# A change to a kernel

A Trainium2 kernel in Tile. Each change is traced through the code before it is run; then its result is given, and at the end why.

## The reference

~~~python
import math
import jax, jax.numpy as jnp
from jax import lax
import numpy as np
D_MODEL = 1024
BATCH = 1
SEQ = 1024
DEPTH = 1
HG_HEADS = 4
HG_DK = 128
HG_DV = 128
HG_WIDTH = HG_HEADS * HG_DK
HG_CHUNK = 64
DA_HEADS = 4
DA_DQK = 64
DA_DV = 2 * DA_DQK
DA_WIDTH = DA_HEADS * DA_DV
DA_QBLOCK = 128
ALIBI_MAX_BIAS = 8.0
D_FF = ((8 * D_MODEL // 3 + 255) // 256) * 256
N_BRANCH = 2
EPS = 1e-6
IN_SIZES = (HG_HEADS * HG_DK, HG_HEADS * HG_DK, HG_HEADS * HG_DV, HG_HEADS * HG_DV,
            DA_HEADS * 2 * DA_DQK, DA_HEADS * 2 * DA_DQK, DA_HEADS * DA_DV,
            N_BRANCH * D_MODEL)
D_IN = sum(IN_SIZES)
kernel_name = "hybrid_hgrn2_diffattn_gated_block"
def _split_points():
    return tuple(int(v) for v in np.cumsum(np.array(IN_SIZES))[:-1])
def rmsnorm(x, gain):
    xf = x.astype(jnp.float32)
    y = xf * lax.rsqrt(jnp.mean(xf * xf, axis=-1, keepdims=True) + EPS)
    return (y * gain.astype(jnp.float32)).astype(x.dtype)
def hgrn2_mix(q_raw, f_raw, i_raw, g_raw, lb, out_gain):
    B, S, _ = q_raw.shape
    f32 = jnp.float32
    lb = lb.astype(f32)
    z = f_raw.astype(f32)
    log_f = jnp.logaddexp(jnp.log(lb), jnp.log1p(-lb) + jax.nn.log_sigmoid(z))
    k = (1.0 - lb) * jax.nn.sigmoid(-z)
    q = jax.nn.silu(q_raw.astype(f32))
    v = i_raw.astype(f32)
    n = S // HG_CHUNK
    def to_chunks(t, d):
        return t.reshape(B, n, HG_CHUNK, HG_HEADS, d).transpose(1, 0, 3, 2, 4)
    causal = jnp.tril(jnp.ones((HG_CHUNK, HG_CHUNK), dtype=bool))
    def step(state, xs):
        qc, kc, vc, lfc = xs
        b = jnp.cumsum(lfc, axis=-2)
        rel = b[..., :, None, :] - b[..., None, :, :]
        decay = jnp.exp(jnp.where(causal[:, :, None], rel, -jnp.inf))
        scores = jnp.einsum('bhtd,bhtsd,bhsd->bhts', qc, decay, kc)
        o = jnp.einsum('bhts,bhse->bhte', scores, vc) + jnp.einsum('bhtd,bhde->bhte', qc * jnp.exp(b), state)
        b_last = b[..., -1:, :]
        new_state = jnp.exp(b_last[..., 0, :])[..., None] * state + jnp.einsum(
            'bhsd,bhse->bhde', kc * jnp.exp(b_last - b), vc)
        return new_state, o
    s0 = jnp.zeros((B, HG_HEADS, HG_DK, HG_DV), f32)
    _, o = lax.scan(step, s0, (to_chunks(q, HG_DK), to_chunks(k, HG_DK),
                               to_chunks(v, HG_DV), to_chunks(log_f, HG_DK)))
    o = o.transpose(1, 0, 3, 2, 4).reshape(B, S, HG_HEADS, HG_DV)
    g = jax.nn.silu(g_raw.astype(f32)).reshape(B, S, HG_HEADS, HG_DV)
    o = rmsnorm(o, out_gain) * g
    return o.reshape(B, S, HG_HEADS * HG_DV).astype(q_raw.dtype)
def diff_attention(q_raw, k_raw, v_raw, lam, lam_init, subln_gain):
    B, S, _ = q_raw.shape
    f32 = jnp.float32
    q = q_raw.reshape(B, S, DA_HEADS, 2, DA_DQK).transpose(0, 2, 3, 1, 4)
    k = k_raw.reshape(B, S, DA_HEADS, 2, DA_DQK).transpose(0, 2, 3, 1, 4)
    v = v_raw.reshape(B, S, DA_HEADS, DA_DV).transpose(0, 2, 1, 3)
    nb = S // DA_QBLOCK
    qb = q.reshape(B, DA_HEADS, 2, nb, DA_QBLOCK, DA_DQK).transpose(3, 0, 1, 2, 4, 5)
    slopes = jnp.exp2(-ALIBI_MAX_BIAS / DA_HEADS * jnp.arange(1, DA_HEADS + 1, dtype=f32))
    key_pos = jnp.arange(S)
    scale = 1.0 / math.sqrt(DA_DQK)
    def block(args):
        qblk, idx = args
        s = jnp.einsum('bhcqd,bhckd->bhcqk', qblk, k).astype(f32) * scale
        dist = (idx * DA_QBLOCK + jnp.arange(DA_QBLOCK))[:, None] - key_pos[None, :]
        alibi = slopes[:, None, None] * dist.astype(f32)[None]
        s = jnp.where(dist >= 0, s - alibi[None, :, None], -jnp.inf)
        p = jax.nn.softmax(s, axis=-1)
        p = p[:, :, 0] - lam * p[:, :, 1]
        return jnp.einsum('bhqk,bhke->bhqe', p.astype(v.dtype), v)
    o = lax.map(block, (qb, jnp.arange(nb)))
    o = o.transpose(1, 0, 3, 2, 4).reshape(B, S, DA_HEADS, DA_DV)
    o = rmsnorm(o, subln_gain) * (1.0 - lam_init)
    return o.reshape(B, S, DA_WIDTH).astype(q_raw.dtype)
def setup_inputs(seed: int = 0) -> dict:
    key = jax.random.key(seed)
    ks = jax.random.split(key, 20)
    nrm = jax.random.normal
    def w(k, shape, fan_in):
        return nrm(k, shape, jnp.float32) * fan_in ** -0.5
    def gain(k, shape):
        return 1.0 + 0.02 * nrm(k, shape, jnp.float32)
    return {
        "x": nrm(ks[0], (BATCH, SEQ, D_MODEL), jnp.float32),
        "lower_bounds": 0.1 * nrm(ks[1], (DEPTH, HG_WIDTH), jnp.float32),
        "norm_mix_pre": gain(ks[2], (DEPTH, D_MODEL)),
        "norm_mix_post": gain(ks[3], (DEPTH, D_MODEL)),
        "norm_ffn_pre": gain(ks[4], (DEPTH, D_MODEL)),
        "norm_ffn_post": gain(ks[5], (DEPTH, D_MODEL)),
        "w_in": w(ks[6], (DEPTH, D_MODEL, D_IN), D_MODEL),
        "hg_out_norm": gain(ks[7], (DEPTH, HG_DV)),
        "da_subln": gain(ks[8], (DEPTH, DA_DV)),
        "lambda_q1": 0.1 * nrm(ks[9], (DEPTH, DA_DQK), jnp.float32),
        "lambda_k1": 0.1 * nrm(ks[10], (DEPTH, DA_DQK), jnp.float32),
        "lambda_q2": 0.1 * nrm(ks[11], (DEPTH, DA_DQK), jnp.float32),
        "lambda_k2": 0.1 * nrm(ks[12], (DEPTH, DA_DQK), jnp.float32),
        "w_up_a": w(ks[13], (DEPTH, HG_WIDTH, D_MODEL), HG_WIDTH),
        "w_up_b": w(ks[14], (DEPTH, DA_WIDTH, D_MODEL), DA_WIDTH),
        "w_out": w(ks[15], (DEPTH, D_MODEL, D_MODEL), D_MODEL),
        "w_ffn_gate": w(ks[16], (DEPTH, D_MODEL, D_FF), D_MODEL),
        "w_ffn_up": w(ks[17], (DEPTH, D_MODEL, D_FF), D_MODEL),
        "w_ffn_down": w(ks[18], (DEPTH, D_FF, D_MODEL), D_FF),
    }
def reference(x, lower_bounds, norm_mix_pre, norm_mix_post, norm_ffn_pre, norm_ffn_post,
              w_in, hg_out_norm, da_subln, lambda_q1, lambda_k1, lambda_q2, lambda_k2,
              w_up_a, w_up_b, w_out, w_ffn_gate, w_ffn_up, w_ffn_down):
    f32 = jnp.float32
    lb_all = jnp.cumsum(jax.nn.softmax(lower_bounds.astype(f32), axis=0), axis=0)
    lb_all = lb_all - lb_all[0:1]
    split_pts = _split_points()
    for l in range(DEPTH):
        h = rmsnorm(x, norm_mix_pre[l])
        proj = jnp.einsum('bsd,de->bse', h, w_in[l])
        q_a, f_a, i_a, g_a, q_b, k_b, v_b, gate_raw = jnp.split(proj, split_pts, axis=-1)
        y_a = hgrn2_mix(q_a, f_a, i_a, g_a, lb_all[l], hg_out_norm[l])
        lam_init = 0.8 - 0.6 * math.exp(-0.3 * l)
        lam = (jnp.exp(jnp.sum(lambda_q1[l].astype(f32) * lambda_k1[l].astype(f32)))
               - jnp.exp(jnp.sum(lambda_q2[l].astype(f32) * lambda_k2[l].astype(f32))) + lam_init)
        y_b = diff_attention(q_b, k_b, v_b, lam, lam_init, da_subln[l])
        gate_a, gate_b = jnp.split(jax.nn.sigmoid(gate_raw), N_BRANCH, axis=-1)
        merged = (gate_a * jnp.einsum('bsc,cd->bsd', y_a, w_up_a[l])
                  + gate_b * jnp.einsum('bsc,cd->bsd', y_b, w_up_b[l]))
        mix = jnp.einsum('bsd,de->bse', merged, w_out[l])
        x = x + rmsnorm(mix, norm_mix_post[l])
        h = rmsnorm(x, norm_ffn_pre[l])
        ff = jax.nn.silu(jnp.einsum('bsd,df->bsf', h, w_ffn_gate[l])) * jnp.einsum('bsd,df->bsf', h, w_ffn_up[l])
        ff = jnp.einsum('bsf,fd->bsd', ff, w_ffn_down[l])
        x = x + rmsnorm(ff, norm_ffn_post[l])
    return x
_drawn_inputs = setup_inputs
def setup_inputs(seed=0):
    import zlib
    import numpy as np
    out = dict(_drawn_inputs(seed))
    spreads = {}
    factors = {'norm_mix_post': 3.636,
     'norm_ffn_pre': 3.454,
     'norm_ffn_post': 16.277,
     'hg_out_norm': 16.819,
     'da_subln': 12.644,
     'lambda_q1': 5.228,
     'lambda_k1': 8.0,
     'lambda_q2': 8.0,
     'lambda_k2': 8.0}
    for name, (base, spread) in spreads.items():
        noise = np.random.default_rng([zlib.crc32(name.encode()), seed]).standard_normal(out[name].shape)
        drawn = base * np.exp(spread * noise) if base else spread * noise
        out[name] = __import__('jax').numpy.asarray(drawn.astype(out[name].dtype))
    for name, factor in factors.items():
        out[name] = (out[name] * factor).astype(out[name].dtype)
    return out
~~~

## The kernel

This version passes the check below. Parts that the changes do not touch are left out, as marked.

~~~python
import math
from contextlib import ExitStack
from functools import partial
from itertools import chain
import concourse.bass as bass
import concourse.tile as tile
from concourse import mybir
from concourse._compat import with_exitstack
from concourse.masks import make_identity
F32 = mybir.dt.float32
F32R = mybir.dt.float32r
U8 = mybir.dt.uint8
AF = mybir.ActivationFunctionType
ALU = mybir.AluOpType
P = 128
S = 1024
D = 1024
KT = D // P
HALF = 512
NH = 4
DEPTH = 1
D_FF = 2816
NF = D_FF // P
EPS = 1e-6
LAM_INIT = 0.8 - 0.6 * math.exp(-0.3 * 0)
SLOPES = [2.0 ** (-8.0 / NH * (h + 1)) for h in range(NH)]
GATES = (1, 2, 3, 4, 6)
HG_RATIO = (0.9, 1.5, 0.9, 1.2)
AT_RATIO = (1.1, 0.85, 1.0, 1.0)
WARM = 13
ORDER = (1, 5, 6, 2, 7, 3, 4)
DOWN_ORDER = (1, 5, 6, 3, 7, 2, 4)
AHEAD = 3
WO_AHEAD = 2
LAG = 4
EARLY = 4
CHUNKS = 4
PAIRS = 2 * CHUNKS
ROWS = range(2 * PAIRS, NF)
STEPS = (2, 8, 32)
ON_DVE = (0, 1, 4)
NMASK = 1 + 3 * len(STEPS)
HG_YIELD = (3, 2, 3)
V_PRE, V_HG, V_DA, V_LB = 0, 8, 9, 10
NVEC = 10 + 4
@with_exitstack
def block_kernel(ctx, tc, xT, x_nat, vecs, gains, lams, masks, m0, w_proj, w_v, w_up, w_out, w_gu, w_down, out):
    nc = tc.nc
    pe, dve, act, pool, sp = nc.tensor, nc.vector, nc.scalar, nc.gpsimd, nc.sync
    const = ctx.enter_context(tc.tile_pool(name="const", bufs=1))
    small = ctx.enter_context(tc.tile_pool(name="small", bufs=3))
    ctx.enter_context(tc.tile_pool(name="pad", bufs=1, side="right")).tile([P, 8], F32, name="pad")
    old = ctx.enter_context(ExitStack())
    wp = old.enter_context(tc.tile_pool(name="wp", bufs=3, side="right"))
    hts = ctx.enter_context(ExitStack())
    actp = hts.enter_context(tc.tile_pool(name="actp", bufs=16, side="right"))
    mix = ctx.enter_context(ExitStack())
    gwp = mix.enter_context(tc.tile_pool(name="gwp", bufs=2, side="right"))
    smx = mix.enter_context(tc.tile_pool(name="smx", bufs=1, side="right"))
    att = ctx.enter_context(ExitStack())
    dram = ctx.enter_context(tc.tile_pool(name="dram", bufs=1, space=bass.MemoryType.DRAM))
    psg = ctx.enter_context(tc.tile_pool(name="psg", bufs=4, space=bass.MemoryType.PSUM))
    psm = ctx.enter_context(tc.tile_pool(name="psm", bufs=4, space=bass.MemoryType.PSUM))
    def gbank():
        return psg.tile([P, HALF], F32, name="gbank")
    def mbank():
        return psm.tile([P, HALF], F32, name="mbank")
    ident = const.tile([P, P], F32, name="ident")
    make_identity(nc, ident)
    ones = const.tile([P, P], F32, name="ones")
    dve.memset(ones, 1.0)
    ones_r = const.tile([P, P], F32R, name="ones_r")
    dve.tensor_copy(out=ones_r, in_=ones)
    mhalf = const.tile([P, 8], F32, name="mhalf")
    pool.memset(mhalf, -0.5)
    eps = const.tile([P, 1], F32, name="eps")
    dve.memset(eps, EPS)
    warm = mbank()
    for _ in range(WARM):
        pe.matmul(warm[:, :P], lhsT=ones, rhs=ones, start=True, stop=True)
    vec = const.tile([P, NVEC], F32, name="vec")
    sp.dma_start(out=vec, in_=vecs)
    mask = const.tile([P, NMASK, 64], U8, name="mask")
    lamv = gwp.tile([P, S], F32, name="gw")[:, :256].rearrange("p (n c) -> p n c", n=4)
    plan, raws, ws, used, hi_copies, pows = [], [], [], [0], [], []
    def fetch_w(n):
        while len(raws) < min(n, len(plan)):
            raw = wp.tile([P, 1024], F32, name="w_raw")
            sp.dma_start(out=raw, in_=plan[len(raws)])
            raws.append(raw)
    def split_w(n):
        fetch_w(n)
        while len(ws) < min(n, len(plan)):
            raw = raws[len(ws)]
            hi = wp.tile([P, 1024], F32R, name="w_hi")
            hi_copies.append(act.copy(out=hi, in_=raw))
            lo = wp.tile([P, 1024], F32R, name="w_lo")
            (dve if len(ws) in ON_DVE else pool).tensor_tensor(out=lo, in0=raw, in1=hi.bitcast(F32), op=ALU.subtract)
            ws.append((hi, lo))
    def next_w():
        i = used[0]
        used[0] += 1
        split_w(i + 2)
        fetch_w(i + 3)
        return [t.rearrange("p (k c) -> p k c", c=P) for t in ws[i]]
    def after(later, earlier, reason):
        dep = mybir.DependencyInfo(mybir.DependencyClass.NoSync, mybir.DependencyReason.DATA)
        tc.add_manual_dep(later.ins, earlier.ins.name, dep, reason=reason)
    def run(gen):
        for _ in gen:
            pass
    def weave(main, filler, ratio=1.0):
        owed = 0.0
        for weight in main:
            owed += weight * ratio
            while owed >= 1.0:
                owed -= 1.0
                next(filler, None)
    def products(banks, w, kts, rhs, first=True, last=True):
        hi, lo = w
        n = len(kts)
        for i, (kw, ka) in enumerate(kts):
            for b, ps in banks:
                pe.matmul(ps, lhsT=hi[:, kw, :], rhs=rhs(ka, b, 0), start=first and i == 0, stop=False)
                pe.matmul(ps, lhsT=hi[:, kw, :], rhs=rhs(ka, b, 1), start=False, stop=False)
            for b, ps in banks:
                pe.matmul(ps, lhsT=lo[:, kw, :], rhs=rhs(ka, b, 0), start=False, stop=last and i == n - 1)
    def rsqrt_mean(out, ss, count):
        w = ss.shape[-1]
        ms = small.tile([P, 8], F32, name="ms")
        dve.tensor_scalar(out=ms[:, :w], in0=ss, scalar1=1.0 / count, scalar2=EPS, op0=ALU.mult, op1=ALU.add)
        pows.append(pool.tensor_tensor(out=out, in0=ms[:, :w], in1=mhalf[:, :w], op=ALU.pow))
    def column_rstd(sqs, nt, out_nat, out_bc):
        exact = nt >= 4
        ps = mbank()
        for t in range(nt):
            for i, sq in enumerate(sqs):
                pe.matmul(ps[:, t:t + 1], lhsT=sq[:, t * P:(t + 1) * P], rhs=ones[:, 0:1],
                          start=i == 0, stop=i == len(sqs) - 1)
        yield 1
        rsqrt_mean(out_nat, ps[:, :nt], float(D))
        yield 0
        parts = [out_nat]
        if exact:
            hi = small.tile([P, 8], F32R, name="rhi")
            lo = small.tile([P, 8], F32, name="rlo")
            dve.tensor_copy(out=hi[:, :nt], in_=out_nat)
            dve.tensor_tensor(out=lo[:, :nt], in0=out_nat, in1=hi.bitcast(F32)[:, :nt], op=ALU.subtract)
            parts = [hi.bitcast(F32), lo]
        for b in range(0, nt, 4):
            w = min(4, nt - b)
            dgs = []
            for i, r in enumerate(parts):
                dg = smx.tile([P, 4, P], F32R if exact else F32, name=f"diag{i}", bufs=1)
# ... lines 155 to 159 left out
                )
                dgs.append(dg)
            yield 2
            pb = mbank()
            for i, dg in enumerate(dgs):
                pe.matmul(pb[:, :w * P], lhsT=ones_r if exact else ones, rhs=dg[:, :w, :].rearrange("p a b -> p (a b)"),
                          start=i == 0, stop=i == len(dgs) - 1)
            act.copy(out=out_bc[:, b * P:(b + w) * P], in_=pb[:, :w * P])
    plan += [w_proj[4], w_proj[0], w_v[0], w_v[1]]
    for h in range(NH):
        plan.append(w_proj[8 + h])
        if h + 1 < NH:
            plan += [w_proj[5 + h], w_proj[1 + h]]
        if h == 1:
            plan += [w_v[2], w_v[3]]
    gates = list(range(16))
    n_gates = [[], [], [], [], []]
    for h, n in enumerate(GATES):
        n_gates[h] = [gates.pop(0) for _ in range(n)]
    plan += [w_v[4], w_v[5]] + [w_proj[20 + i] for i in n_gates[0]]
    plan += [w_proj[12], w_proj[16]]
    for h in range(NH):
        plan.append(w_proj[20 + n_gates[h + 1][0]])
        if h == 0:
            plan += [w_v[6], w_v[7]]
        plan += [w_proj[20 + i] for i in n_gates[h + 1][1:]]
        if h + 1 < NH:
            plan += [w_proj[13 + h], w_proj[17 + h]]
    plan += [w_up[j] for j in range(KT)]
    def hrhs(kt, n, part):
        return hT[kt][n][:, part, :]
    proj_kts = [(k, k) for k in range(KT)]
    def project(idx, sink, bank=gbank):
        w = next_w()
        banks = [(n, bank()) for n in range(2)]
        for k in range(KT):
            products(banks, w, [(k, k)], hrhs, first=k == 0, last=k == KT - 1)
            if k == KT - 1:
                sink([ps for _, ps in banks])
            yield
    def values(pair, sink):
        pw = [next_w() for _ in range(2)]
        v = vp.tile([P, 8, 256], F32, name="v")
        sink(v)
        for t in range(8):
            ps = gbank()
            n, o = divmod(t * P, HALF)
            for kt in range(KT):
                hi, lo = (a.rearrange("p k c -> p (k c)").rearrange("p (k c) -> p k c", c=256)
                          for a in pw[kt // 4])
                a = hT[kt][n][:, :, o:o + P]
                pe.matmul(ps[:, :256], lhsT=a[:, 0, :], rhs=hi[:, kt % 4, :], start=kt == 0, stop=False)
                pe.matmul(ps[:, :256], lhsT=a[:, 0, :], rhs=lo[:, kt % 4, :], start=False, stop=False)
                pe.matmul(ps[:, :256], lhsT=a[:, 1, :], rhs=hi[:, kt % 4, :], start=False, stop=kt == KT - 1)
                if kt == 3:
                    yield
            act.activation(out=v[:, t, :], in_=ps[:, :256], func=AF.Copy, scale=rstd_n[:, t:t + 1])
            yield
    hT = [[None] * 2 for _ in range(KT)]
    rstd_n = const.tile([P, 8], F32, name="rstd_n")
    rstd_b = mix.enter_context(tc.tile_pool(name="rsp", bufs=1, side="right")).tile([P, S], F32, name="rstd_b")
    alibi = mix.enter_context(tc.tile_pool(name="alp", bufs=1, side="right")).tile([P, S], F32, name="alibi")
    vp = att.enter_context(tc.tile_pool(name="vp", bufs=2))
    vs = {}
    with tc.tile_pool(name="start", bufs=2) as start:
        sqs = start.tile([P, S], F32, name="sqs", bufs=1)
        xrs = []
        for kt in range(KT):
            if kt < 2:
                fetch_w(kt + 1)
            xr = start.tile([P, S], F32, name="xr", bufs=KT)
            sp.dma_start(out=xr, in_=xT[kt * P:(kt + 1) * P, :])
            xrs.append(xr)
            if kt == 0:
                split_w(1)
            elif kt == 1:
                split_w(2)
            g = vec[:, V_PRE + kt:V_PRE + kt + 1]
            for n in range(2):
                cs = slice(n * HALF, (n + 1) * HALF)
                t = actp.tile([P, 2, HALF], F32R, name="act")
                hT[kt][n] = t
                h_last = act.activation(out=t[:, 0, :], in_=xr[:, cs], func=AF.Copy, scale=g)
                l_last = dve.scalar_tensor_tensor(out=t[:, 1, :], in0=xr[:, cs], scalar=g,
                                                  in1=t.bitcast(F32)[:, 0, :], op0=ALU.mult, op1=ALU.subtract)
        fetch_w(3)
        sp.dma_start(out=lamv, in_=lams)
        f0_banks, q0_banks = [], []
        f0 = project(4, f0_banks.append)
        q0 = project(0, q0_banks.append, mbank)
        v0 = values(0, partial(vs.__setitem__, 0))
        for kt in range(KT):
            next(f0)
            next(q0)
            sq = sqs if kt == 0 else start.tile([P, S], F32, name="sq", bufs=3)
            after(act.activation(out=sq, in_=xrs[kt], func=AF.Square), h_last, "the squares follow the splits")
            if kt:
                after(dve.tensor_tensor(out=sqs, in0=sqs, in1=sq, op=ALU.add), l_last, "the squares follow the splits")
        run(f0)
        run(q0)
        next(v0)
        weave(column_rstd([sqs], 8, rstd_n, rstd_b), chain(["first"], v0))
    lb = const.tile([P, NH], F32, name="lb")
    om = const.tile([P, NH], F32, name="om")
    lbw = vec[:, V_LB:V_LB + NH]
    le = small.tile([P, NH], F32, name="le")
    lr = small.tile([P, NH], F32, name="lr")
    dve.tensor_tensor(out=le, in0=lbw, in1=lbw, op=ALU.subtract)
    act.activation(out=le, in_=le, func=AF.Exp)
    dve.reciprocal(out=lr, in_=le)
    dve.tensor_tensor(out=le, in0=le, in1=lr, op=ALU.mult)
    dve.tensor_tensor(out=lb, in0=le, in1=le, op=ALU.subtract)
    dve.tensor_scalar(out=om, in0=lb, scalar1=-1.0, scalar2=1.0, op0=ALU.mult, op1=ALU.add)
    dots = small.tile([P, 2], F32, name="dots")
    lprod = smx.tile([P, 2, 64], F32, name="lprod", bufs=1)
    dve.tensor_tensor(out=lprod, in0=lamv[:, 0::2, :], in1=lamv[:, 1::2, :], op=ALU.mult)
    dve.tensor_reduce(out=dots, in_=lprod, op=ALU.add, axis=mybir.AxisListType.X)
    act.activation(out=dots, in_=dots, func=AF.Exp)
    neglam = const.tile([P, 1], F32, name="neglam")
    dve.tensor_tensor(out=neglam, in0=dots[:, 1:2], in1=dots[:, 0:1], op=ALU.subtract)
    dve.tensor_scalar(out=neglam, in0=neglam, scalar1=-LAM_INIT, scalar2=None, op0=ALU.add)
    gda = const.tile([P, 1], F32, name="gda")
    dve.tensor_scalar(out=gda, in0=vec[:, V_DA:V_DA + 1], scalar1=1.0 - LAM_INIT, scalar2=None, op0=ALU.mult)
    def evac(out, banks, scale=None):
        for n, ps in enumerate(banks):
            cs = slice(n * HALF, (n + 1) * HALF)
            if scale is None:
                dve.tensor_tensor(out=out[:, cs], in0=ps, in1=rstd_b[:, cs], op=ALU.mult)
            else:
                dve.scalar_tensor_tensor(out=out[:, cs], in0=ps, scalar=scale, in1=rstd_b[:, cs],
                                         op0=ALU.mult, op1=ALU.mult)
    y_dram = [dram.tile([P, S], F32, name=f"y{i}") for i in range(8)]
    g_dram = [dram.tile([P, S], F32, name=f"g{i}") for i in range(16)]
    hgx = ExitStack()
    hg = hgx.enter_context(tc.tile_pool(name="hg", bufs=12))
    gp = hgx.enter_context(tc.tile_pool(name="gp", bufs=2))
    def work():
        return hg.tile([P, S], F32, name="hgw")
    def heads_out(o8, gate, gain, row):
        y = work() if gate is not None else at.tile([P, S], F32, name="atw")
        for n in range(2):
            pt = mbank()
            for t in range(4):
                pe.transpose(out=pt[:, t * P:(t + 1) * P], in_=o8[:, (n * 4 + t) * P:(n * 4 + t + 1) * P],
                             identity=ident)
            cs = slice(n * HALF, (n + 1) * HALF)
            if gate is not None:
                dve.scalar_tensor_tensor(out=y[:, cs], in0=pt, scalar=gain, in1=gate[:, cs],
                                         op0=ALU.mult, op1=ALU.mult)
            else:
                act.activation(out=y[:, cs], in_=pt, func=AF.Copy, scale=gain)
        sp.dma_start(out=y_dram[row], in_=y)
    hx = [{} for _ in range(NH)]
    def put_f(h, banks):
        z = work()
        evac(z, banks)
        f = work()
        act.activation(out=f, in_=z, func=AF.Sigmoid)
        k = work()
        act.activation(out=k, in_=z, func=AF.Sigmoid, scale=-1.0)
        dve.tensor_scalar(out=f, in0=f, scalar1=om[:, h:h + 1], scalar2=lb[:, h:h + 1], op0=ALU.mult, op1=ALU.add)
        dve.tensor_scalar(out=k, in0=k, scalar1=om[:, h:h + 1], scalar2=None, op0=ALU.mult)
        hx[h]["f"], hx[h]["k"] = f, k
    def put_silu(h, name, banks):
        z = work()
        evac(z, banks)
        s = work()
        act.activation(out=s, in_=z, func=AF.Sigmoid)
        dve.tensor_tensor(out=s, in0=s, in1=z, op=ALU.mult)
        hx[h][name] = s
    def hgrn(h, v, vo):
# ... lines 331 to 334 left out
        def block_scores(g, put):
            for t in range(0, 8, 2):
                ps = mbank()[:, :6 * 64].rearrange("p (t i w) -> p t i w", t=2, w=64)
                for i in range(2):
                    pe.matmul(ps[:, i, :, :], lhsT=k[:, (t + i) * P:(t + i + 1) * P],
                              rhs=g[:, :, (t + i) * 64:(t + i + 1) * 64], start=True, stop=True)
                put(t, ps)
        def keep(t, data, c, mi):
            dst = sc3[:, t:t + 2, :].rearrange("p t (b two c) -> p t b two c", two=2, c=c)[:, :, :, 1, :]
            m = mask[:, mi, :].rearrange("p (b c) -> p b c", c=c)
            dve.copy_predicated(out=dst, mask=m[:, None, :, :].broadcast_to([P, 2, P // (2 * c), c]),
                                data=data.rearrange("p t (b c) -> p t b c", c=c))
        g = gp.tile([P, 3, S // 2], F32, name="g")
        q2, k2, f2 = (a.rearrange("p (b two) -> p b two", two=2) for a in (q, k, f))
        act.copy(out=g[:, 0:2, :], in_=q.rearrange("p (b two) -> p two b", two=2))
        dve.tensor_tensor(out=q, in0=q, in1=f, op=ALU.mult)
        act.copy(out=g[:, 2, :], in_=q2[:, :, 1])
        yield 1
        def put_first(t, ps):
            dve.tensor_tensor(out=sc3[:, t:t + 2, :].rearrange("p t (b two) -> p t two b", two=2),
                              in0=ps[:, :, 0:2, :], in1=ident.rearrange("p (b two) -> p two b", two=2)[:, None, :, :]
                              .broadcast_to([P, 2, 2, 64]), op=ALU.mult)
            keep(t, ps[:, :, 2, :], 1, 0)
# ... lines 358 to 364 left out
        for si, c in enumerate(STEPS):
# ... lines 366 to 368 left out
            g = gp.tile([P, 3, S // 2], F32, name="g")
# ... lines 370 to 377 left out
            def put(t, ps):
                keep(t, ps[:, :, 0, :], c, 3 * si + 1)
                keep(t, ps[:, :, 1, :], 2 * c, 3 * si + 2)
                keep(t, ps[:, :, 2, :], 2 * c, 3 * si + 3)
# ... lines 382 to 422 left out
        ss = small.tile([P, 8], F32, name="ss")
        rs = small.tile([P, 8], F32, name="rs")
        po = [mbank() for _ in range(2)]
        junk = smx.tile([P, P], F32, name="junk", bufs=2)
# ... lines 427 to 441 left out
    def aw(dt):
        return at.tile([P, S], dt, name="atw")
    ax = [{} for _ in range(NH)]
    def put_q(h, banks):
        zq = aw(F32)
        evac(zq, banks, scale=1.0 / (8.0 * SLOPES[h]))
        qs = []
        for c in range(2):
            t = aw(F32R)
            r, x = slice(c * 64, c * 64 + 64), slice(64 - c * 64, 128 - c * 64)
            act.copy(out=t[r], in_=zq[r])
            dve.tensor_tensor(out=t[x], in0=zq[r], in1=t.bitcast(F32)[r], op=ALU.subtract)
            qs.append(t)
        ax[h]["q"] = qs
# ... lines 456 to 468 left out
    def attn(h, v, vo):
        qs, ks = ax[h]["q"], ax[h]["k"]
        o = at.tile([P, S], F32, name="ato", bufs=1)
        ss = small.tile([P, 8], F32, name="ss")
        rs = small.tile([P, 8], F32, name="rs")
        st = {}
        def scores(i):
            L = (i + 1) * P
            ps_, sums = [], []
            for c in range(2):
                s = sm.tile([P, S], F32, name="s")
                mx = small.tile([P, 2], F32, name="mx")
# ... lines 481 to 492 left out
                nm = small.tile([P, 1], F32, name="nm")
# ... lines 494 to 496 left out
                sm_ = small.tile([P, 1], F32, name=f"sum{c}")
# ... lines 498 to 500 left out
            r1 = small.tile([P, 1], F32, name="r1")
            dve.reciprocal(out=r1, in_=sums[0])
            rho = small.tile([P, 1], F32, name="rho")
# ... lines 504 to 511 left out
        for i in range(8):
# ... lines 513 to 516 left out
            pT = sm.tile([P, S], F32, name="pT", bufs=1)
# ... lines 518 to 530 left out
            junk = smx.tile([P, P], F32, name="junk", bufs=2)
# ... lines 532 to 538 left out
    def gate_proj(i):
        def sink(b):
            t = gwp.tile([P, S], F32, name="gw")
            evac(t, b)
            sp.dma_start(out=g_dram[i], in_=t)
        return project(20 + i, sink)
# ... lines 545 to 547 left out
    maskf = gwp.tile([P, S], F32, name="gw")[:, :NMASK * 64].rearrange("p (l t) -> p l t", t=64)
    sp.dma_start(out=maskf, in_=masks)
    after(pool.tensor_copy(out=mask, in_=maskf), pows[0], "the masks are used after the statistics")
    sp.dma_start(out=alibi, in_=m0)
# ... lines 552 to 564 left out
    at = att.enter_context(tc.tile_pool(name="at", bufs=10, reuse_waits="tile"))
    sm = att.enter_context(tc.tile_pool(name="sm", bufs=4, reuse_waits="tile"))
    run(project(12, partial(put_q, 0)))
    run(project(16, partial(put_k, 0)))
    def split(dst, src, eng=pool):
        copied = act.copy(out=dst[:, 0], in_=src)
        eng.tensor_tensor(out=dst[:, 1], in0=src, in1=dst.bitcast(F32)[:, 0], op=ALU.subtract)
        return copied
    slots = []
    def more_slots(n, side="left"):
        slots.append(ctx.enter_context(tc.tile_pool(name=f"slots{len(slots)}", bufs=n, side=side, reuse_waits="tile")))
    def slot(p):
        return slots[p].tile([P, 4 * S], F32, name="slot")
    def cuts(s, width, lo=0, hi=4 * S):
        return [s[:, o:o + width] for o in range(lo, hi, width)]
    def two(a):
        return a.bitcast(F32R).rearrange("p (two c) -> p two c", two=2)
    class Ring:
        def __init__(self, parts):
            self.parts, self.i = list(parts), 0
        def take(self):
            self.i += 1
            return self.parts[(self.i - 1) % len(self.parts)]
    class Cutter:
        def __init__(self, width, pools):
            self.width, self.parts, self.pools = width, [], Ring(pools)
        def take(self):
            if not self.parts:
                self.parts = cuts(slot(self.pools.take()), self.width)
            return self.parts.pop(0)
    yT = []
    def load_y():
        for i in range(8):
            yr = tmp.take()
            sp.dma_start(out=yr, in_=y_dram[i])
            row = []
            for n in range(2):
                t = two(y_cut.take())
                split(t, yr[:, n * HALF:(n + 1) * HALF], dve)
                row.append(t)
                yield
            yT.append(row)
# ... lines 607 to 633 left out
    def put_wo(eng):
        raw = tmp.take()
        sp.dma_start(out=raw, in_=w_out[len(wo)])
        t = two(w_cut.take())
        act.copy(out=t[:, 0], in_=raw)
        lo = eng.tensor_tensor(out=t[:, 1], in0=raw, in1=t.bitcast(F32)[:, 0], op=ALU.subtract)
        if len(wo) >= WO_AHEAD and eng is dve:
            after(lo, m_last, "the merged branches go first")
        wo.append(t)
    up_a = [(k, k) for k in range(4)]
    up_b = [(k, k) for k in range(4, 8)]
    mT = []
    for j in range(KT):
        w = next_w()
        gs = []
        for br in range(2):
            g = tmp.take()
            sp.dma_start(out=g, in_=g_dram[br * 8 + j])
            act.activation(out=g, in_=g, func=AF.Sigmoid)
            gs.append(g)
        for br, kts in enumerate((up_a, up_b)):
            banks = [(n, gbank()) for n in range(2)]
            products(banks, w, kts, lambda k, n, part: yT[k][n][:, part, :])
            for n, ps in banks:
                cs = slice(n * HALF, (n + 1) * HALF)
                dve.tensor_tensor(out=gs[br][:, cs], in0=gs[br][:, cs], in1=ps, op=ALU.mult)
        row = []
        for n in range(2):
            cs = slice(n * HALF, (n + 1) * HALF)
            dve.tensor_tensor(out=gs[0][:, cs], in0=gs[0][:, cs], in1=gs[1][:, cs], op=ALU.add)
            t = two(m_cuts[n].take())
            act.copy(out=t[:, 0], in_=gs[0][:, cs])
            m_last = (dve if j == KT - 1 else pool).tensor_tensor(out=t[:, 1], in0=gs[0][:, cs],
                                                                  in1=t.bitcast(F32)[:, 0], op=ALU.subtract)
            row.append(t)
        mT.append(row)
        if j >= KT - WO_AHEAD:
            put_wo(pool)
    for k in range(WO_AHEAD, KT):
        put_wo(dve if k % 2 else pool)
    old.close()
    x2_dram = [dram.tile([P, S], F32, name=f"x2_{t}") for t in range(8)]
    T = {}
    def new_T(i, p):
        T[i] = slot(p).bitcast(F32R).rearrange("p (two k c) -> p two k c", two=2, k=4)
# ... lines 679 to 681 left out
    hl_more = ctx.enter_context(tc.tile_pool(name="hl_more", bufs=2, side="right", reuse_waits="tile"))
    x_h = cuts(slot(2), S)
    x_ring, h_ring = Ring(x_h[:2]), Ring(x_h[2:])
    ag, gpost, gpre, raw0 = cuts(slot(2), S)
    for i, g in enumerate((gpost, gpre)):
        sp.dma_start(out=g, in_=gains[i])
    hf = Cutter(S, [0, 1])
    def rstd(ss):
        ms = small.tile([P, 1], F32, name="ms1")
        if ss.shape[-1] == 2:
            dve.scalar_tensor_tensor(out=ms, in0=ss[:, 0:1], scalar=ss[:, 1:2], in1=eps, op0=ALU.add, op1=ALU.add)
        else:
            dve.tensor_tensor(out=ms, in0=ss, in1=eps, op=ALU.add)
        r = small.tile([P, 1], F32, name="r1")
        pool.tensor_tensor(out=r, in0=ms, in1=mhalf[:, 0:1], op=ALU.pow)
        return r
    xs, hs, fs = {}, {}, {}
    def load_x(t):
        if t < 8:
            xs[t] = x_ring.take()
            sp.dma_start(out=xs[t], in_=x_nat[t * P:(t + 1) * P, :])
    def residual(t, banks):
        x = xs.pop(t)
        h = h_ring.take()
        ss = small.tile([P, 2], F32, name="ss2")
        for d, ps in enumerate(banks):
            cs = slice(d * HALF, (d + 1) * HALF)
            act.activation(out=h[:, cs], in_=ps, func=AF.Square, scale=1.0 / 32.0, accum_out=ss[:, d:d + 1])
            dve.tensor_tensor(out=ag[:, cs], in0=ps, in1=gpost[:, cs], op=ALU.mult)
        r = rstd(ss)
        yield
        dve.scalar_tensor_tensor(out=x, in0=ag, scalar=r, in1=x, op0=ALU.mult, op1=ALU.add)
        sp.dma_start(out=x2_dram[t], in_=x)
        s2 = small.tile([P, 1], F32, name="ss1")
        act.activation(out=ag, in_=x, func=AF.Square, scale=1.0 / 32.0, accum_out=s2)
        dve.tensor_tensor(out=h, in0=x, in1=gpre, op=ALU.mult)
        r = rstd(s2)
        for d in range(2):
            cs = slice(d * HALF, (d + 1) * HALF)
            act.activation(out=h[:, cs], in_=h[:, cs], func=AF.Copy, scale=r)
        hs[t] = h
    def four(a):
        return a.rearrange("p (k c) -> p k c", c=P)
    def put_T(i, b, src, eng):
        blk = slice(b * P, (b + 1) * P)
        t = T[i]
        act.copy(out=t[:, 0, :, blk], in_=four(src))
        eng.tensor_tensor(out=t[:, 1, :, blk], in0=four(src),
                          in1=t.bitcast(F32)[:, 0, :, blk], op=ALU.subtract)
    def transposed(t):
        h, b = hs.pop(t), t % 4
        f = fs[t] = hf.take().rearrange("p (two c) -> p two c", two=2)
        pts = []
        for g in range(2):
            pt = mbank()
            for k in range(4):
                o = (4 * g + k) * P
                pe.transpose(out=pt[:, k * P:(k + 1) * P], in_=h[:, o:o + P], identity=ident)
            pts.append(pt)
        if t < 4:
            for g, pt in enumerate(pts):
                act.copy(out=f[:, g, :], in_=pt)
                put_T(1 + g, b, f[:, g, :], dve)
            return
        a = fs[b]
        act.copy(out=f[:, 1, :], in_=pts[1])
        dve.tensor_tensor(out=f[:, 0, :], in0=pts[0], in1=a[:, 0, :], op=ALU.subtract)
        dve.tensor_tensor(out=a[:, 0, :], in0=pts[1], in1=f[:, 0, :], op=ALU.subtract)
        put_T(5, b, f[:, 0, :], dve)
        dve.tensor_tensor(out=a[:, 1, :], in0=a[:, 1, :], in1=a[:, 0, :], op=ALU.subtract)
        dve.tensor_tensor(out=f[:, 0, :], in0=f[:, 1, :], in1=pts[0], op=ALU.subtract)
    def out_mults(ps, k, t, d):
        m, w = mT[k][t // 4], wo[k]
        a, c = slice(t % 4 * P, t % 4 * P + P), slice(d * HALF, (d + 1) * HALF)
        pe.matmul(ps, lhsT=m[:, 0, a], rhs=w[:, 0, c], start=k == 0, stop=False)
        pe.matmul(ps, lhsT=m[:, 0, a], rhs=w[:, 1, c], start=False, stop=False)
        pe.matmul(ps, lhsT=m[:, 1, a], rhs=w[:, 0, c], start=False, stop=k == KT - 1)
    due = []
    def tick():
        for e in due:
            e[1] -= 1
        while due and due[0][1] <= 0:
            transposed(due.pop(0)[0])
    prep_eng = [dve]
    raw_ring, hl_ring, sum_ring = Ring([raw0]), Ring([hl_more.tile([P, S], F32, name="hl") for _ in range(2)]), Ring([])
    def load_raw(src, ring=raw_ring):
        t = ring.take()
        sp.dma_start(out=t, in_=src)
        return t
    class Unit:
        def __init__(self, src_a, src_b):
            self.src, self.raw, self.s, self.hl = (src_a, src_b), [None, None], {}, {}
        def part(self, r):
            if self.raw[r] is None:
                self.raw[r] = load_raw(self.src[r])
            return self.raw[r]
        def quarter(self, r, c):
            return self.part(r)[:, c * HALF:(c + 1) * HALF]
        def sum(self, a, b, op):
            t = sum_ring.take()
            dve.tensor_tensor(out=t, in0=a, in1=b, op=op)
            return t
        def prep(self, i):
            if i in self.hl:
                return
            q = self.quarter
            if i == 1:
                src = q(0, 0)
            elif i == 2:
                src = q(0, 1)
            elif i == 4:
                src = q(1, 1)
            elif i == 5:
                src = self.s[5] = self.sum(q(1, 0), q(1, 1), ALU.add)
            elif i == 6:
                src = self.s[6] = self.sum(self.s[5], q(0, 0), ALU.subtract)
            elif i == 7:
                src = self.sum(q(0, 0), q(1, 0), ALU.subtract)
            else:
                src = self.sum(q(0, 1), self.s[6], ALU.subtract)
            t = two(hl_ring.take())
            split(t, src, prep_eng[0])
            self.hl[i] = t
    t2_dram = [[dram.tile([P, 2, HALF], F32, name=f"t2_{p}_{i}") for i in range(8)] for p in range(NF // 2)]
    ff, ev = {}, Ring([])
    class GateUp(Unit):
        def __init__(self, f):
            super().__init__(w_gu[2 * f], w_gu[2 * f + 1])
            self.f, self.e = f, {}
        def product(self, i):
            e = self.e
            self.prep(i)
            if i in (1, 5):
                e["X" if i == 1 else "Z"] = gbank() if i == 1 else mbank()
            ps = mbank() if i == 2 else e["Z" if i in (5, 3) else "X"]
            on = i not in (1, 5, 2)
            hl, t = self.hl[i], T[i]
            for c in range(4):
                w = slice(c * P, (c + 1) * P)
                pe.matmul(ps, lhsT=hl[:, 0, w], rhs=t[:, 0, c, :], start=not on and c == 0, stop=False,
                          skip_group_check=on)
                pe.matmul(ps, lhsT=hl[:, 0, w], rhs=t[:, 1, c, :], start=False, stop=False, skip_group_check=on)
                pe.matmul(ps, lhsT=hl[:, 1, w], rhs=t[:, 0, c, :], start=False, stop=c == 3, skip_group_check=on)
            self.hl[i] = True
            if i in (1, 5, 6):
                e[i] = ev.take()
                act.copy(out=e[i], in_=ps)
            elif i == 2:
                dve.tensor_tensor(out=e[1], in0=e[1], in1=ps, op=ALU.add)
                act.activation(out=e[1], in_=e[1], func=AF.Silu)
            elif i == 7:
                dve.tensor_tensor(out=e[5], in0=e[5], in1=ps, op=ALU.add)
            elif i == 3:
                dve.tensor_tensor(out=e[6], in0=e[6], in1=ps, op=ALU.add)
                act.activation(out=e[6], in_=e[6], func=AF.Silu)
            else:
                dve.tensor_tensor(out=e[1], in0=e[1], in1=ps, op=ALU.mult)
            self.done = getattr(self, "done", 0) + 1
# ... lines 840 to 842 left out
    def pair_sums(p):
        (f11, f12), (f21, f22) = ff.pop(2 * p), ff.pop(2 * p + 1)
        def put(i, src, eng):
            t = two(st_ring.take())
            split(t, src, eng)
            sp.dma_start(out=t2_dram[p][i], in_=t.bitcast(F32))
        if p >= PAIRS:
            for i, src in enumerate((f11, f12, f21, f22)):
# ... lines 851 to 855 left out
        yield
        dve.tensor_tensor(out=t1, in0=f12, in1=f11, op=ALU.subtract)
        put(5, t1, dve)
        yield
        dve.tensor_tensor(out=t2, in0=f22, in1=t1, op=ALU.subtract)
        put(6, t2, dve)
        yield
        put(2, f21, dve)
        yield
        dve.tensor_tensor(out=f12, in0=f22, in1=f12, op=ALU.subtract)
        put(7, f12, dve)
        yield
        put(3, f22, dve)
        yield
        dve.tensor_tensor(out=f21, in0=f21, in1=t2, op=ALU.subtract)
        put(4, f21, dve)
        yield
    units = [GateUp(f) for f in range(NF)]
    load_x(0)
    load_x(1)
    lefts = [gbank() for _ in range(4)]
    for k in range(KT):
        for t in range(4):
            out_mults(lefts[t], k, t, 0)
    for t in range(8):
        if t == 4:
            new_T(5, 1)
        ps = [lefts[t] if t < 4 else gbank(), mbank()]
        for k in range(KT):
            for d in range(2 if t >= 4 else 1):
                out_mults(ps[-1] if t < 4 else ps[d], k, t, 1 if t < 4 else d)
            if k % (4 if t < 4 else 2) == (3 if t < 4 else 1):
                tick()
        rest = residual(t, ps)
        next(rest)
        if t == 7:
            for i in (6, 3, 7):
                new_T(i, 0)
            raw_ring.parts = cuts(slot(1), S)
            hl_ring.parts += cuts(slot(1), S)
            mixed = slot(1)
            sum_ring.parts = cuts(mixed, HALF, 0, 3 * HALF)
            ev.parts = cuts(mixed, HALF, 3 * HALF) + cuts(slot(2), HALF)
            units[1].prep(1)
            units[1].prep(2)
        run(rest)
        load_x(t + 2)
        due.append([t, LAG - (t >= 4)])
        if t == 6:
            units[0].prep(1)
            units[0].prep(2)
    def late_T():
        while due:
            tick()
            yield
        for i, n, g in ((6, 0, 0), (3, 1, 1), (7, 1, 0), (4, 0, 1)):
            if i == 4:
                new_T(4, 2)
            for b in range(4):
                put_T(i, b, fs[b + 4 * n][:, g, :], pool if b == 1 else dve)
                if b % 2:
                    yield
    seq = [(u, i) for u in range(EARLY) for i in (1, 2)]
    for u in range(EARLY):
        seq += [(u, 5)] + [(u - 1, 4)] * (u > 0) + [(u, i) for i in (6, 3, 7)]
    seq += [(EARLY, 1), (EARLY - 1, 4)] + [(EARLY, i) for i in ORDER[1:]]
# ... lines 922 to 925 left out
    def fetch_T2(n):
        while len(T2) < min(n, len(order2)):
            c, i = order2[len(T2)]
            ts = []
            for p in (2 * c, 2 * c + 1):
                t = two(f4.take())
                sp.dma_start(out=t.bitcast(F32), in_=t2_dram[p][i])
                ts.append(t)
            T2.append(ts)
    class Down(Unit):
        def __init__(self, p):
            super().__init__(w_down[2 * p], w_down[2 * p + 1])
        def quarter(self, r, c):
            return self.part(c)[:, r * HALF:(r + 1) * HALF]
    downs = [Down(p) for p in range(PAIRS)]
    lates, side = late_T(), []
    preps = [(units[u], i, x) for x, (u, i) in enumerate(seq)]
    preps += [(downs[2 * c + q], i, len(seq) + x) for x, (c, i) in enumerate(order2) for q in range(2)]
    def prepare(x):
        while preps and preps[0][2] <= x:
            unit, i, _ = preps.pop(0)
            unit.prep(i)
    for x, (u, i) in enumerate(seq):
        prepare(min(x + (2 if x < 2 * EARLY else AHEAD), len(seq) + 1))
        if x == 4 * EARLY:
            prep_eng[0] = pool
        if x < 2 * EARLY and i == 2:
            units[u].raw = [None, None]
        if side and next(side[0], "end") == "end":
            side.pop(0)
        units[u].product(i)
        if lates and next(lates, "end") == "end":
            lates = None
            more = slot(0)
            st_ring = Ring(cuts(more, S, 0, 3 * S))
            ft = cuts(more, HALF, 3 * S)
            f4 = Cutter(S, [1, 0, 0, 0, 0, 0])
        if u % 2 and u in ff:
            side.append(pair_sums(u // 2))
        if x == len(seq) - 14:
            fetch_T2(2)
    acc = cuts(slot(0), S) + cuts(slot(1), S)
    fetch_T2(4)
    GOES = {1: [(0, 0)], 2: [(0, 0)], 6: [(0, 1)], 3: [(0, 1)], 5: [(0, 1), (1, 1)], 7: [(1, 1)], 4: [(1, 0)]}
    keep_x, begun = {}, set()
    def down(x):
# ... lines 972 to 974 left out
        for m in range(4):
            if i == 1:
                keep_x[m] = gbank()
            ps = keep_x[m] if i == 1 or on else mbank()
            b = slice(m * P, (m + 1) * P)
            for q in range(2):
# ... lines 981 to 1027 left out
    def load_x2(t):
        if t < 8:
            xs[t] = x_ring.take()
            sp.dma_start(out=xs[t], in_=x2_dram[t])
    load_x2(0)
    load_x2(1)
    for t in range(8):
        a, x = acc[t], xs.pop(t)
        b = slice(t % 4 * P, t % 4 * P + P)
        ss = small.tile([P, 2], F32, name="ss2")
        ag = ag_ring.take()
# ... lines 1039 to 1055 left out
_INS = ["xT", "x_nat", "vecs", "gains", "lams", "masks", "m0", "w_proj", "w_v", "w_up", "w_out", "w_gu", "w_down"]
# ... lines 1057 to 1059 left out
    def chunks(w):
        k, c = w.shape
        return w.reshape(k // P, P, c // P, P).transpose(2, 1, 0, 3).reshape(c // P, P, k)
    def cols(v):
        return v.reshape(-1, P).T
# ... lines 1065 to 1096 left out
def kernel(**inputs):
# ... lines 1098 to 1102 left out
    args = [nc.dram_tensor(n, arrays[n].shape, mybir.dt.from_np(arrays[n].dtype), kind="ExternalInput").ap()
            for n in _INS]
    args.append(nc.dram_tensor("out", (S, D), F32, kind="ExternalOutput").ap())
# ... lines 1106 to 1110 left out
~~~

## The check

Each version is built for the chip and then run in the instruction-level simulator with its race detector on. The run must end, and the outputs must be finite and agree with the reference within bounds. A version can fail by a data race, a semaphore race, a deadlock, NaN or inf, wrong values, a read of memory that it has not written, or a refusal by the build. The simulator fills memory that was never written with NaN and refuses most reads of bytes that still belong to an earlier tile. Tile gives a tile its slot at its first write; tiles of one tag take their slots in the order in which the code first writes them, while other ready work may be reordered; a deadlock over slots is found when the kernel is built.

## Change 1, to the kernel above

~~~diff
--- before.py
+++ after.py
@@ -27,18 +27,18 @@
 GATES = (1, 2, 3, 4, 6)
 HG_RATIO = (0.9, 1.5, 0.9, 1.2)
 AT_RATIO = (1.1, 0.85, 1.0, 1.0)
-WARM = 13
+WARM = 11
 ORDER = (1, 5, 6, 2, 7, 3, 4)
 DOWN_ORDER = (1, 5, 6, 3, 7, 2, 4)
 AHEAD = 3
 WO_AHEAD = 2
-LAG = 4
+LAG = (11.5, 8.2, 10.9)
 EARLY = 4
 CHUNKS = 4
 PAIRS = 2 * CHUNKS
 ROWS = range(2 * PAIRS, NF)
 STEPS = (2, 8, 32)
-ON_DVE = (0, 1, 4)
+ON_DVE = (3, 4)
 NMASK = 1 + 3 * len(STEPS)
 HG_YIELD = (3, 2, 3)
 V_PRE, V_HG, V_DA, V_LB = 0, 8, 9, 10
@@ -97,6 +97,16 @@
             lo = wp.tile([P, 1024], F32R, name="w_lo")
             (dve if len(ws) in ON_DVE else pool).tensor_tensor(out=lo, in0=raw, in1=hi.bitcast(F32), op=ALU.subtract)
             ws.append((hi, lo))
+    first_k, other_k = slice(0, 2 * P), slice(2 * P, D)
+    def load_piece(i, cs):
+        if len(raws) <= i:
+            raws.append(wp.tile([P, 1024], F32, name="w_raw"))
+            ws.append([wp.tile([P, 1024], F32R, name=n) for n in ("w_hi", "w_lo")])
+        sp.dma_start(out=raws[i][:, cs], in_=plan[i][:, cs])
+    def split_piece(i, cs):
+        hi, lo = ws[i]
+        act.copy(out=hi[:, cs], in_=raws[i][:, cs])
+        dve.tensor_tensor(out=lo[:, cs], in0=raws[i][:, cs], in1=hi.bitcast(F32)[:, cs], op=ALU.subtract)
     def next_w():
         i = used[0]
         used[0] += 1
@@ -225,15 +235,21 @@
         sqs = start.tile([P, S], F32, name="sqs", bufs=1)
         xrs = []
         for kt in range(KT):
-            if kt < 2:
-                fetch_w(kt + 1)
             xr = start.tile([P, S], F32, name="xr", bufs=KT)
-            sp.dma_start(out=xr, in_=xT[kt * P:(kt + 1) * P, :])
             xrs.append(xr)
             if kt == 0:
-                split_w(1)
-            elif kt == 1:
-                split_w(2)
+                load_piece(0, first_k)
+                for n in range(2):
+                    cs = slice(n * HALF, (n + 1) * HALF)
+                    sp.dma_start(out=xr[:, cs], in_=xT[kt * P:(kt + 1) * P, cs])
+                load_piece(1, first_k)
+                split_piece(0, first_k)
+            else:
+                sp.dma_start(out=xr, in_=xT[kt * P:(kt + 1) * P, :])
+            if 1 <= kt <= 2:
+                load_piece(kt - 1, other_k)
+            if 2 <= kt <= 3:
+                split_piece(kt - 2, other_k)
             g = vec[:, V_PRE + kt:V_PRE + kt + 1]
             for n in range(2):
                 cs = slice(n * HALF, (n + 1) * HALF)
@@ -242,6 +258,8 @@
                 h_last = act.activation(out=t[:, 0, :], in_=xr[:, cs], func=AF.Copy, scale=g)
                 l_last = dve.scalar_tensor_tensor(out=t[:, 1, :], in0=xr[:, cs], scalar=g,
                                                   in1=t.bitcast(F32)[:, 0, :], op0=ALU.mult, op1=ALU.subtract)
+            if kt == 0:
+                split_piece(1, first_k)
         fetch_w(3)
         sp.dma_start(out=lamv, in_=lams)
         f0_banks, q0_banks = [], []
@@ -700,20 +718,23 @@
         if t < 8:
             xs[t] = x_ring.take()
             sp.dma_start(out=xs[t], in_=x_nat[t * P:(t + 1) * P, :])
+    def squares(junk, ss, ps):
+        act.activation(out=junk[:, 0:ps.shape[-1]], in_=ps, func=AF.Square, scale=1.0 / 32.0, accum_out=ss)
     def residual(t, banks):
         x = xs.pop(t)
         h = h_ring.take()
-        ss = small.tile([P, 2], F32, name="ss2")
+        ss = left_ss[:, 2 * t:2 * t + 2] if t < 4 else small.tile([P, 2], F32, name="ss2")
         for d, ps in enumerate(banks):
             cs = slice(d * HALF, (d + 1) * HALF)
-            act.activation(out=h[:, cs], in_=ps, func=AF.Square, scale=1.0 / 32.0, accum_out=ss[:, d:d + 1])
+            if t >= 4 or d:
+                squares(raw0 if t < 4 else h, ss[:, d:d + 1], ps)
             dve.tensor_tensor(out=ag[:, cs], in0=ps, in1=gpost[:, cs], op=ALU.mult)
         r = rstd(ss)
         yield
         dve.scalar_tensor_tensor(out=x, in0=ag, scalar=r, in1=x, op0=ALU.mult, op1=ALU.add)
         sp.dma_start(out=x2_dram[t], in_=x)
         s2 = small.tile([P, 1], F32, name="ss1")
-        act.activation(out=ag, in_=x, func=AF.Square, scale=1.0 / 32.0, accum_out=s2)
+        squares(raw0 if t < 6 else ag, s2, x)
         dve.tensor_tensor(out=h, in0=x, in1=gpre, op=ALU.mult)
         r = rstd(s2)
         for d in range(2):
@@ -741,7 +762,6 @@
         if t < 4:
             for g, pt in enumerate(pts):
                 act.copy(out=f[:, g, :], in_=pt)
-                put_T(1 + g, b, f[:, g, :], dve)
             return
         a = fs[b]
         act.copy(out=f[:, 1, :], in_=pts[1])
@@ -757,9 +777,9 @@
         pe.matmul(ps, lhsT=m[:, 0, a], rhs=w[:, 1, c], start=False, stop=False)
         pe.matmul(ps, lhsT=m[:, 1, a], rhs=w[:, 0, c], start=False, stop=k == KT - 1)
     due = []
-    def tick():
+    def tick(us):
         for e in due:
-            e[1] -= 1
+            e[1] -= us
         while due and due[0][1] <= 0:
             transposed(due.pop(0)[0])
     prep_eng = [dve]
@@ -877,6 +897,9 @@
     for k in range(KT):
         for t in range(4):
             out_mults(lefts[t], k, t, 0)
+    left_ss = small.tile([P, 8], F32, name="ss")
+    for t in range(4):
+        squares(raw0, left_ss[:, 2 * t:2 * t + 1], lefts[t])
     for t in range(8):
         if t == 4:
             new_T(5, 1)
@@ -884,8 +907,10 @@
         for k in range(KT):
             for d in range(2 if t >= 4 else 1):
                 out_mults(ps[-1] if t < 4 else ps[d], k, t, 1 if t < 4 else d)
-            if k % (4 if t < 4 else 2) == (3 if t < 4 else 1):
-                tick()
+            tick(0.68 if t < 4 else 1.36)
+            if t >= 4 and k == 1:
+                for g in range(2):
+                    put_T(1 + g, t - 4, fs[t - 4][:, g, :], dve)
         rest = residual(t, ps)
         next(rest)
         if t == 7:
@@ -900,13 +925,13 @@
             units[1].prep(2)
         run(rest)
         load_x(t + 2)
-        due.append([t, LAG - (t >= 4)])
+        due.append([t, LAG[0 if t < 4 else 1 if t < 7 else 2]])
         if t == 6:
             units[0].prep(1)
             units[0].prep(2)
     def late_T():
         while due:
-            tick()
+            tick(2.73)
             yield
         for i, n, g in ((6, 0, 0), (3, 1, 1), (7, 1, 0), (4, 0, 1)):
             if i == 4:
~~~

### Trace

1. The diff, hunk by hunk.
 - Constants: `WARM` becomes 11, `LAG` becomes the tuple (11.5, 8.2, 10.9), `ON_DVE` becomes (3, 4).
 - `load_piece`, `split_piece`: column pieces 0:256 and 256:1024 of tags `w_raw`, `w_hi`, `w_lo`.
 - Start loop: weights 0 and 1 load and split in pieces, and `xr` for kt=0 loads in halves.
 - `squares`: scratch `raw0`, `h` or `ag`; `left_ss` takes tag `ss` of pool `small`.
 - `transposed`: for t < 4 it no longer calls `put_T`.
 - `tick(us)`: subtracts a time, and is called at every k.
 - Before the t loop: four squares of `lefts[t]` into `left_ss`.
 - t loop: `put_T(1 + g, t - 4, ...)` at t >= 4, k == 1.
 - `due.append` uses the tuple; `late_T` calls `tick(2.73)`.

2. Warm-up and constants. Eleven matmuls with start=True into `warm[:, :P]` form eleven closed groups from the written `ones`. `ON_DVE` chooses only between `dve` and `pool` for a subtraction from SBUF to SBUF, which both engines can do. Nothing here alters values.

3. Weight pieces. Is every byte of weights 0 and 1 loaded and split once?
 - At kt=0, `load_piece(0, first_k)` appends raw 0 and its hi/lo pair, then `load_piece(1, first_k)` appends number 1. `split_piece(0, first_k)` follows, and `split_piece(1, first_k)` closes the iteration.
 - At kt=1, columns 256:1024 of raw 0 load. At kt=2 those of raw 1 load and those of weight 0 split. At kt=3 those of weight 1 split.
 - Then `fetch_w(3)` finds two raws and adds one. The `next_w` of `f0` calls `split_w(2)`, which finds two entries and does nothing. The `next_w` of `q0` calls `split_w(3)`, which splits raw 2 on `pool`.
 - Three raws fit the three buffers. Both pieces of hi and lo are written before `f0` starts. The new entry is a list, and `for t in ws[i]` accepts one.
 - `hi_copies` loses two entries. No printed line reads it, and any unseen use is left open.

4. The `xr` halves at kt=0 cover columns 0:512 and 512:1024. The later reads `xr[:, cs]` and `in_=xrs[kt]` follow both DMAs in the code, so the tracked dependency covers them.

5. Squares and `left_ss`. Are both columns of each pair written before `rstd` reads them? For t < 4, column 2t comes from the early loop over `lefts[t]`, and column 2t+1 from `residual` with d=1, because `if t >= 4 or d` skips d=0. The pair passed to `rstd` is `left_ss[:, 2 * t:2 * t + 2]`, with last dimension 2, so it takes the branch that sums two columns. The accumulations land in disjoint columns. ScalarE reading PSUM with an accumulator output is legal. This closes.

6. `raw0` as scratch. Is it still scratch when `raw_ring` loads a weight into it? The residuals of t=0..5 write it. The first `load_raw` shown follows t=6, in `units[0].prep(1)`; at t=6 the scratch is `h` for the first squares and `ag` for the second. The DMA therefore comes after the last junk write in program order, and Tile orders overlapping accesses. At t=7 the ring moves to `slot(1)`. For t >= 4 both halves of the first squares go to `h[:, 0:512]`, which is junk until `tensor_tensor(out=h, in0=x, in1=gpre)` rewrites all of `h`. This closes.

7. Deferred `put_T`. Is `fs[t - 4]` present and unmodified at k == 1? This needs the tick counts.
 - One t < 4 iteration subtracts 8 × 0.68 = 5.44, and one t >= 4 iteration subtracts 8 × 1.36 = 10.88.
 - Entry 0 is appended at the end of t=0 with 11.5. After t=1 it stands at 6.06, after t=2 at 0.62, and at t=3, k=0 it reaches -0.06, so `transposed(0)` is issued there.
 - Entry 1 is issued by the same count at t=4, k=0. Entry 2 has 6.06 after t=3 and turns negative at t=4, k=4. Entry 3 has 0.62 after t=4 and goes at t=5, k=0.
 - The tick precedes the `put_T` test, and the reads of `fs[0..3]` fall at t=4, 5, 6, 7, each after its transpose.
 - Entry 4 has 8.2 and goes at t=5, k=6; entries 5 and 6 go at t=6 and t=7, k=6. They modify `fs[b]` only after `put_T` read it. The presence of `fs` closes.

8. The same counts against the ring of `h`. Is the `h` of block 0 still intact when `transposed(0)` reads it at t=3, k=0? The ring is `Ring(x_h[2:])`, where `x_h = cuts(slot(2), S)` has 4S/S = 4 parts, so the ring has two. Takes are made once per `residual`: t=0 gets part 0, t=1 gets part 1, and t=2 gets part (3-1)%2 = 0.
 - Before the change there were two ticks per t < 4, so the lag of 4 ran out at t=2, k=7, just before `residual(2, ps)`.
 - Now entry 0 has 0.62 left when the k loop of t=2 ends. `next(rest)` takes part 0 without writing it, since `squares` goes to `raw0`.
 - `run(rest)` then executes `dve.tensor_tensor(out=h, in0=x, in1=gpre, op=ALU.mult)` and the two scaled copies into part 0, and sets `hs[2] = h`.

9. Does anything preserve the old contents? `hs[0]` holds only an access pattern on part 0, not a copy. The diff leaves `h_ring` at two parts. Both parts lie in one `slot(2)` tile, so no slot release or new tile intervenes. Tile follows program order: the transpose at t=3 waits for the writes of t=2 and reads those. `transposed(0)` thus transposes rows 256:384 in place of rows 0:128.

10. Next trips. Part 1 is rewritten by `residual(3)` while entry 1 still has 0.62, so `transposed(1)` at t=4, k=0 reads block 3. `transposed(2)` at t=4, k=4 precedes `residual(4)` and reads its own block. `transposed(3)` at t=5, k=0 precedes `residual(5)` and is right. Entry 4 goes before `residual(6)` and entry 5 before `residual(7)`; both are right. Blocks 0 and 1 are the ones lost.

11. Effect. `fs[0]` and `fs[1]` feed `put_T(1..2)`, and through `transposed(4)` and `transposed(5)` also the sums for T[5], T[6], T[3], T[7] and T[4]. The gate and up products for the first half of the sequence, and the combinations with the second half, mix foreign tokens. All data is finite and was written. The residual `x2_dram` rows are right, but the feed-forward term added to them is not, and `norm_ffn_post` was scaled by 16.277. The error is of the order of that term itself.

12. Remaining places. `late_T` loops until `due` is empty; entry 7, with 10.9, drains in four ticks of 2.73 (10.92). In the printed lines of this stage, slots `f` are first written before T[1], as before. Parts of `_layout`, `down`, `pair_sums` and others are left out and carry nothing needed here.

13. Weighing. No deadlock or unwritten read appears in the printed lines; nor does a race, because Tile orders every overlap by program order. The one fault found is certain on every schedule: the lag of 11.5 exceeds the 10.88 that two iterations supply, so a two-part ring is rewritten before its transpose. The forecast is a run that ends with finite wrong values.

Verdict before the run: it gives wrong values (chance of passing: 4 in 100).

### Result

The version gave wrong values.

~~~text
output 0 (1, 1024, 1024): relative error 6.885e-01 (under 2e-2 is asked for); farthest at (0, 6, 1003): -55.58787536621094 for 49.11219787597656
~~~

## Trying a fix

Step 8 found it: `LAG[0]` of 11.5 outlasts the 10.88 of two iterations, so the two-part `h_ring` is rewritten before its transpose. The error of 6.885e-01, farthest at row 6 of block 0, fits. A shorter lag needs no third buffer.

~~~diff
--- before.py
+++ after.py
@@ -33,5 +33,5 @@
 AHEAD = 3
 WO_AHEAD = 2
-LAG = (11.5, 8.2, 10.9)
+LAG = (10.8, 8.2, 10.9)
 EARLY = 4
 CHUNKS = 4
~~~

Sixteen ticks of 0.68 take 10.8 to -0.08, so `transposed(0)` and `transposed(1)` fall at k=7 of t=2 and t=3, before `residual` rewrites their parts. Blocks 2 and 3 go at t=4, k=3 and k=7, before their `put_T`. The two transposes in t=4 need four `mbank` tiles beside the open one, but the earlier copies free theirs. First writes of `slot` keep their order. A second hidden value fault is the main risk. Chance of passing: 92 in 100.

The patched version passed the check.

The run confirms that blocks 0 and 1 transposed in time remove the fault; the patched version was not run on a chip. The patch cures it: each transpose is now issued before its part is rewritten, with no edge added. It gives up 0.7 of the lag, also for blocks 2 and 3, each issued one tick earlier although the ring did not ask for it. No printed line shows another place to mend. The other hunks passed only together.

## Why change 1 failed

The rule that decides it comes from the code: `hs[t] = h` keeps a view, not a copy, and `h_ring` hands a part out again after two takes. Tile orders the overlap as written, so a late read follows the wrong write without a race. The earlier kernel was protected by `LAG = 4` with two ticks per iteration, which fired at t=2, k=7.

A chip would be harmed too: the wrong order is in the program itself (not run).

The trace in hindsight. Steps 8 and 9 decided it, and the counts of steps 7 and 10 hold.

Step 11 is too wide in "The gate and up products for the first half of the sequence": only the columns of blocks 0 and 1, rows 0:256, hold foreign tokens; blocks 2 and 3 are right. Step 11 is false in listing T[3] and T[7] among the sums fed by `fs[0]` and `fs[1]`: `late_T` fills them from `fs[b + 4]`, where `transposed` leaves `pts[1]` and `pts[1]` minus `pts[0]`, both of the second half alone. T[5], T[6] and T[4] do take the wrong blocks through `a`. A quarter of the rows wrong, with a dominant feed-forward term, likely explains the size of the relative error.

The patched version keeps the piecewise loads, the squares and the later `put_T`, which settles for the check the doubts about them, `hi_copies` in step 3 among them. No second fault showed.

To carry over. When a change retimes deferred reads of buffers handed out by a hand-made ring, sum the countdown to the iteration that rewrites the same part and confirm the read is issued first; Tile will order a late read correctly after the wrong write and raise no race.
